# A change to a kernel

A Trainium2 kernel in raw Bass. Each change is traced through the code before it is run; then its result is given, and at the end why.

## The inputs

From the reference program:

~~~python
D_MODEL = 1024
BATCH = 1
SEQ = 512
DEPTH = 2
DEC_BATCH = 8
DEC_SEQ = 8
PAST_LEN = 256
PAGE_SIZE = 128
N_META = 16
N_EVEN = (DEPTH + 1) // 2
N_ODD = DEPTH // 2
A_HEAD_DIM = 64
A_HEADS = (D_MODEL // 2) // A_HEAD_DIM
A_KV_HEADS = 2
IDX_HEADS = 4
IDX_DIM = 64
TOPK_MAX = 256
META_BONUS = 1e30
Q_BLOCK = 128
ROPE_THETA = 500000.0
ROPE_FRAC = 4
DN_DK = 128
DN_DV = 128
DN_HEADS = (D_MODEL // 2) // DN_DV
CONV_W = 4
HG_DK = 128
HG_HEADS = D_MODEL // HG_DK
HG_DV = D_MODEL // HG_HEADS
CHUNK = 64
D_FF = 4 * D_MODEL
A_Q_W = A_HEADS * A_HEAD_DIM
A_KV_W = A_KV_HEADS * A_HEAD_DIM
IDX_Q_W = IDX_HEADS * IDX_DIM
DN_QK_W = DN_HEADS * DN_DK
DN_V_W = DN_HEADS * DN_DV
CONV_DIM = 2 * DN_QK_W + DN_V_W
EVEN_SPLITS = (A_Q_W, A_KV_W, A_KV_W, IDX_Q_W, IDX_DIM, IDX_HEADS, CONV_DIM, DN_HEADS, DN_HEADS, DN_V_W)
EVEN_IN = A_Q_W + 2 * A_KV_W + IDX_Q_W + IDX_DIM + IDX_HEADS + CONV_DIM + 2 * DN_HEADS + DN_V_W
EVEN_OUT = A_Q_W + DN_V_W
HG_F = HG_HEADS * HG_DK
~~~

The reference program's inputs, by name, type and shape:

~~~text
x_prompt: float32 [1, 512, 1024]
x_sample: float32 [8, 8, 1024]
cache_k: float32 [1, 20, 128, 2, 64]
cache_v: float32 [1, 20, 128, 2, 64]
cache_ik: float32 [1, 20, 128, 64]
state_conv: float32 [1, 8, 3, 1536]
state_delta: float32 [1, 8, 4, 128, 128]
state_hgrn: float32 [1, 8, 8, 128, 128]
page_table: int32 [8, 2]
meta: float32 [16, 1024]
ln_mix: float32 [2, 1024]
ln_ffn: float32 [2, 1024]
ln_final: float32 [1024]
w_in_e: float32 [1, 1024, 3148]
w_out_e: float32 [1, 1024, 1024]
dn_conv: float32 [1, 4, 1536]
dn_a_log: float32 [1, 4]
dn_dt_bias: float32 [1, 4]
dn_norm: float32 [1, 128]
w_in_o: float32 [1, 1024, 4096]
w_out_o: float32 [1, 1024, 1024]
hg_lb: float32 [2, 1024]
hg_norm: float32 [1, 128]
w_up: float32 [2, 1024, 4096]
w_down: float32 [2, 4096, 1024]
~~~

## The kernel

This version passes the check below. Parts that the changes do not touch are left out, as marked.

~~~python
from contextlib import ExitStack
import numpy as np
import concourse.bass as bass
from concourse import mybir
F32 = mybir.dt.float32
F32R = mybir.dt.float32r
I32 = mybir.dt.int32
ALU = mybir.AluOpType
ACT = mybir.ActivationFunctionType
AX = mybir.AxisListType
P = 128
D = 1024
KT = D // P
NS, QS = 8, 8
SAMP = NS * QS
META = 16
HEAD = SAMP + META
SEQ = 512
T = HEAD + SEQ
HALF = T // 2
NT = 1 + SEQ // P
PAST, PAGE = 256, 128
NPG = PAST // PAGE
NPOOL = 20
GROUP = 8
SLOTS = 4
A_HEADS, KVH, HD = 8, 2, 64
IDX_HEADS = 4
DNH = 4
HGH = 8
CONV_W = 4
NSEG = NS + 1
# ... lines 33 to 36 left out
U_EVEN, U_OUT_E, U_FFN, U_ODD, U_OUT_O = 24, 8, 64, 32, 8
VUNITS = 8
UNITS = U_EVEN + U_OUT_E + U_FFN + U_ODD + U_OUT_O + U_FFN
# ... lines 40 to 42 left out
ROWS = [HEAD] + [P] * (NT - 1)
COL0 = [0] + [HEAD + P * i for i in range(NT - 1)]
LEVELS = 7
HLEVELS = 6
HC = 64
# ... lines 48 to 62 left out
    cos, sin = np.ones((P, T)), np.zeros((P, T))
# ... lines 64 to 68 left out
    seg = np.full(P, -1)
# ... lines 70 to 109 left out
def hybrid_step(nc, x, consts, keep, at, w, wsmall, vecs, stconv, sdelta, shgrn, kpages, ikpages, vpages, ptab,
                y, krows, vrows, ikrows, convo_p, convo_s, delta_p, delta_s, hgrn_p, hgrn_s):
    ctx = ExitStack()
    with ctx:
        def sb(name, shape, dt=F32):
            return ctx.enter_context(nc.sbuf_tensor(name, shape, dt))
        def sem(name):
            return ctx.enter_context(nc.semaphore(name))
        ps = ctx.enter_context(nc.psum_tensor("ps", [P, 8, 512], F32))
# ... lines 119 to 123 left out
        x_lo, hid, _, wsp, x_hi = overlay(("x_lo", [P, KT, T], F32R), ("hid", [P, 2, GROUP, T], F32R),
                                          ("gap", [P, NARENA - NX - NSPLIT - 2 * GROUP * T], F32),
                                          ("wsp", [P, 2, 2, KT * P], F32R), ("x_hi", [P, KT, T], F32R))
# ... lines 127 to 131 left out
        vec = sb("vec", [P, vecs.shape[1]])
        sq = sb("sq", [P, 2, T])
        rn = sb("rn", [P, T])
# ... lines 135 to 138 left out
        def C(name):
            a, n = at[name]
            return cst[:, a:a + n]
        def region(a, *dims):
            n = int(np.prod(dims))
            assert a + n <= NARENA, (a, dims)
            v = arena[:, a:a + n]
            if len(dims) == 1:
                return v
            if len(dims) == 2:
                return v.rearrange("p (a b) -> p a b", a=dims[0])
            return v.rearrange("p (a b c) -> p a b c", a=dims[0], b=dims[1])
        V_LN = 0
        V_CONV = 40
        V_DN, V_HGN = 88, 89
# ... lines 154 to 156 left out
        lbv = sb("lbv", [P, 2, 8])
        proj = region(0, 24, T)
# ... lines 159 to 163 left out
        S = {}
        def sg(name):
            if name not in S:
                S[name] = sem(name)
            return S[name]
# ... lines 169 to 175 left out
            def link(ins, name=None):
                s_ = sg(name) if name else chain
                counts[s_.name] = counts.get(s_.name, 0) + 1
                ins.then_inc(s_, 1)
                eng.wait_ge(s_, counts[s_.name])
            return link
        dlink = linker(nc.vector, dve_chain)
        alink = linker(nc.scalar, act_chain)
# ... lines 184 to 214 left out
        def act_root(dst, sums, scale, bias, logs, roots):
            nc.scalar.activation(pairs(dst), sums, ACT.Ln, scale=scale, bias=bias).then_inc(sg(logs), 1)
            counts[logs] = counts.get(logs, 0) + 1
            nc.scalar.wait_ge(sg(logs), counts[logs])
            nc.scalar.activation(dst, dst, ACT.Exp, scale=-0.5).then_inc(sg(roots), 1)
# ... lines 220 to 225 left out
                    mm = nc.tensor.matmul(ps[:, 6 + e, 0:HALF], C("ones"), sq[:, k % 2, e * HALF:(e + 1) * HALF],
                                          start=(k == 0), stop=(k == KT - 1))
# ... lines 228 to 238 left out
        def act_x_hi(src, k, ready, n):
            nc.scalar.wait_ge(sg(ready), n)
            nc.scalar.activation(x_hi[:, k, :], src[:, k, :], ACT.Copy).then_inc(sg("x_hi"), 1)
        split_count = [0]
        def dve_x_lo(src, k):
            split_count[0] += 1
            nc.vector.wait_ge(sg("x_hi"), split_count[0])
            nc.vector.tensor_tensor(x_lo[:, k, :], src[:, k, :], x_hi[:, k, :].bitcast(F32), ALU.subtract)\
                .then_inc(sg("x_split"), 1)
# ... lines 248 to 286 left out
        def act_dense(groups, u0, dst, func, more=True):
# ... lines 288 to 373 left out
        G_BETA, G_G, G_IW, G_A, G_B, G_C, G_ED = range(7)
# ... lines 375 to 479 left out
                    mm = nc.tensor.matmul(ps[:, 2 * (n % 2) + e, 0:HALF], C("ones"),
                                          sq[:, n % 2, e * HALF:(e + 1) * HALF], start=True, stop=True)
# ... lines 482 to 487 left out
        xflat = xn.rearrange("p k t -> p (k t)")
# ... lines 489 to 494 left out
        X = [region(512 * t, 4, P) for t in range(NT)]
# ... lines 496 to 506 left out
        def bank(b, R=P, C_=P):
# ... lines 508 to 541 left out
                    mm = nc.tensor.transpose(bank(0, R)[:, hd], kT(hd, t), C("ident"))
# ... lines 543 to 668 left out
        sp_st = sb("sp_st", [P, 2, 4, P])
# ... lines 670 to 683 left out
                mm = nc.tensor.transpose(bank(1, HEAD)[:, hd], rT[:, hd, 0:HEAD], C("ident"))
# ... lines 685 to 690 left out
                        nc.tensor.matmul(bank(1, R)[:, hd], ct[:, 8 + hd, COL0[t]:COL0[t] + R], C("ident"),
                                         start=True, stop=False)
# ... lines 693 to 737 left out
        def act_gdn_scan():
            for t in range(NT):
# ... lines 740 to 747 left out
                for hd in range(DNH):
                    ins = nc.scalar.activation(vnew[0:R, hd, :], bank(2, R)[:, hd], ACT.Copy,
                                               scale=G(G_BETA)[0:R, t, hd:hd + 1])
                ins.then_inc(sg("sc_vn"), 1)
        def dve_gdn_scan(link):
# ... lines 753 to 755 left out
            for t in range(NT):
# ... lines 757 to 772 left out
                for hd in range(DNH):
                    ins = nc.vector.scalar_tensor_tensor(out=sp_st[:, (t + 1) % 2, hd, :], in0=sp_st[:, t % 2, hd, :],
# ... lines 775 to 779 left out
        def gate_norm(eng, nh, o, z, nv, tag, base_bank):
            if eng == "act":
                for n in range(nh):
                    if n == 0:
                        nc.scalar.wait_ge(*o["ready"])
                    if n >= 2:
                        nc.scalar.wait_ge(sg(tag + "_mm"), n - 1)
                    nc.scalar.activation(sq[:, n % 2, :], o["v"](n), ACT.Square).then_inc(sg(tag + "_sq"), 1)
                    nc.scalar.wait_ge(sg(tag + "_mm"), n + 1)
                    if n:
                        nc.scalar.wait_ge(sg(tag + "_x"), n)
                    act_root(rn[:, :], ps[:, base_bank:base_bank + 2, 0:HALF], 1.0 / P, C("eps"), tag + "_ln",
                             tag + "_rt")
                    if n:
                        act_x_hi(xn, KT - nh + n - 1, tag + "_out", n)
                act_x_hi(xn, KT - 1, tag + "_out", nh)
                return
            if eng == "pe":
                for n in range(nh):
                    nc.tensor.wait_ge(sg(tag + "_sq"), n + 1)
                    if n:
                        nc.tensor.wait_ge(sg(tag + "_ln"), n)
                    for e in range(2):
                        mm = nc.tensor.matmul(ps[:, base_bank + e, 0:HALF], C("ones"),
                                              sq[:, n % 2, e * HALF:(e + 1) * HALF], start=True, stop=True)
                    mm.then_inc(sg(tag + "_mm"), 1)
                return
            for n in range(nh):
                nc.vector.wait_ge(sg(tag + "_rt"), n + 1)
                dlink(nc.vector.scalar_tensor_tensor(out=o["v"](n), in0=o["v"](n), scalar=vec[:, nv:nv + 1],
                                                     in1=rn[:, :], op0=ALU.mult, op1=ALU.mult), tag + "_x")
                nc.vector.tensor_tensor(xn[:, KT - nh + n, :], o["v"](n), z(n), ALU.mult).then_inc(sg(tag + "_out"), 1)
                if n:
# ... lines 813 to 823 stand in the diff
        sc, wk, gt, eq, cum = [region(2608 + 512 * n, 512) for n in range(5)]
        rel = [region(2608 + 2560 + 512 * n, 512) for n in range(2)]
# ... lines 826 to 828 left out
        best = sb("best", [P, 8])
        cnt = sb("cnt", [P, 2])
        SEL = [(t, ROWS[t], P * t) for t in range(1, NT)] + [(0, SAMP, PAST + SAMP)]
        def pool_sample_queries():
# ... lines 833 to 837 left out
            for s in range(NS):
                c = slice(QS * s, QS * (s + 1))
                ins = nc.gpsimd.tensor_copy(iqpad[:, :, s, c], proj[:, IQ0:IQ0 + 2, c])
# ... lines 841 to 957 left out
        def pe_logits(n):
            it = ITEMS[n]
            W = width(it)
# ... lines 961 to 999 left out
                mm = nc.tensor.transpose(ps[0:K, tb, tc:tc + P], lm[n % 2][:, c:c + K], C("ident"))
# ... lines 1001 to 1040 left out
                    mm = nc.tensor.transpose(ps[:, 7, P * u:P * (u + 1)], on[:, P * u:P * (u + 1)], C("ident"))
            else:
                mm = nc.tensor.transpose(ps[0:HD, 7, 0:P], on[:, 0:HD], C("ident"))
# ... lines 1044 to 1059 left out
        def dve_attention(link):
            for n in range(len(ITEMS) + 2):
                if n < len(ITEMS):
                    it = ITEMS[n]
                    W = width(it)
# ... lines 1065 to 1073 left out
                if 1 <= n <= len(ITEMS):
# ... lines 1075 to 1081 left out
                    if it[0] == "p" and it[1] == 4:
                        ins = nc.vector.tensor_copy(pT[m % 2][:, 4, :], ps[:, 5, P:2 * P])
# ... lines 1084 to 1101 left out
        def act_attention():
            for n in range(len(ITEMS) + 2):
# ... lines 1104 to 1127 left out
                if n - 2 in DONE:
# ... lines 1129 to 1135 left out
                    for e in range(2):
                        if it[0] == "s":
                            g, a = it[1:]
                            src = ps[0:HD, 7, 0:P].rearrange("p (s h q) -> p h s q", s=4, h=4)[:, e::2]
                            dst = xn[HD * e:HD * (e + 1), 2 * g:2 * g + 2, 32 * a:32 * (a + 1)]\
                                .rearrange("p h (s q) -> p h s q", s=4)
                        else:
                            src = ps[0:HD, 7, 0:P].rearrange("p (h q) -> p h q", h=8)[:, e::2]
                            dst = xn[HD * e:HD * (e + 1), 0:4, SAMP:HEAD]
# ... lines 1145 to 1160 stand in the diff
        def pe_values5():
            for j in range(VUNITS):
                a, q = j // 4, j % 4
                nc.tensor.wait_ge(w_lo, Units.values + j + 1)
                nc.tensor.wait_ge(bank_free, Units.values + 2)
                wh, wl = wsp[:, j % 2, 0, :], wsp[:, j % 2, 1, :]
                for t in range(NT):
                    if a and q == 0 and v_bank(a, t) < NT:
                        nc.tensor.wait_ge(sg("v_out"), v_bank(a, t) + 1)
# ... lines 1170 to 1177 left out
        def act_values5():
            for j in range(VUNITS):
# ... lines 1180 to 1182 left out
                if q == 3:
                    nc.scalar.wait_ge(w_used, Units.values + j + 1)
                    for t in range(NT):
                        nc.scalar.activation(v5[0:ROWS[t], t, 512 * a:512 * (a + 1)], ps[0:ROWS[t], v_bank(a, t), :],
                                             ACT.Copy).then_inc(sg("v_out"), 1)
# ... lines 1188 to 1191 left out
        def blocks(v, l):
            b = 1 << l
            return v[:, FROM[l]:T].rearrange("p (n o b) -> p n o b", o=2, b=b)
        NL = HLEVELS + 1
        def ends(v):
            out = []
            for a, n, c in ((0, NS, QS), (SAMP, 1, META), (HEAD, SEQ // HC, HC)):
# ... lines 1199 to 1431 stand in the diff
                    sp.wait_ge(w_lo, SLOTS * i + (SLOTS * a + s + 1))
                    sp.dma_start(ring[:, s, :], w[SLOTS * i + (SLOTS * (a + 1) + s)]).then_inc(w_in[s], 16)
        block = ctx.enter_context(nc.Block())
        @block.sync
        def _(sp):
            sp.dma_start(h[:, :, :], x).then_inc(x_in, 16)
            for s in range(SLOTS):
                sp.dma_start(ring[:, s, :], w[s]).then_inc(w_in[s], 16)
            sp_weights(sp, 0, U_EVEN // SLOTS)
            sp.wait_ge(sg("pt_in"), 16)
            sp.wait_ge(w_used, U_EVEN)
            for s in range(NS):
                for g in range(NPG):
                    pg = sp.value_load(pt_sb[0:1, NPG * s + g:NPG * s + g + 1], min_val=0, max_val=NPOOL - 1)
                    c = slice(PAGE * g, PAGE * (g + 1))
                    sp.dma_start(kp[:, s, c], kpages[pg]).then_inc(sg("pages_in"), 16)
# ... lines 1448 to 1454 stand in the diff
            sp.wait_ge(sg("hs_out0"), 16 * (HGH // 2))
            sp.wait_ge(sg("hs_out1"), 16 * (HGH // 2))
            sp.wait_ge(sg("hp_out"), 16)
        @block.gpsimd
        def _(pool):
            pool.dma_start(pt_sb[:, :], ptab).then_inc(sg("pt_in"), 16)
            pool.wait_ge(w_used, U_EVEN)
# ... lines 1462 to 1480 left out
            pool.wait_ge(sg("sc_s"), NT)
            pool.dma_start(delta_s, st).then_inc(sg("state_out"), 16)
# ... lines 1483 to 1489 stand in the diff
            act.dma_start(vec[:, :], vecs).then_inc(const_in, 16)
            act.dma_start(wsm, wsmall).then_inc(small_in, 16)
# ... lines 1492 to 1511 left out
            gate_norm("act", DNH, O_E, z_e, V_DN, "ge", 6)
            act_out(Units.out_e)
            act_norm(1)
            act_ffn(0, Units.ffn0)
            act_norm(2)
            act.wait_ge(sg("state_out"), 32)
# ... lines 1518 to 1530 stand in the diff
            act_norm(4)
        @block.vector
        def _(dve):
            dve.wait_ge(const_in, 32)
            dlink(nc.vector.memset(mx[:, :], 0.0), "bank_free")
            dlink(nc.vector.memset(mx[:, :], 0.0), "bank_free")
# ... lines 1537 to 1557 left out
            dve_ffn(0, Units.ffn0)
            dve_norm(2, xn)
            dve_w_los(3, Units.odd)
            for j in range(VUNITS - 2):
                dve_w_lo(Units.values, VUNITS, 0, j + 2)
# ... lines 1563 to 1575 stand in the diff
            dve_norm(4, xn)
        @block.tensor
        def _(pe):
# ... lines 1579 to 1591 left out
            pe_dense(1, Units.out_e, 1)
            pe_norm(1)
            pe_ffn(0, Units.ffn0)
            pe_norm(2)
            pe_dense(3, Units.odd, 3)
# ... lines 1597 to 1604 stand in the diff
            pe_norm(4)
def unit_columns():
# ... lines 1607 to 1622 left out
def kernel(x_prompt, x_sample, cache_k, cache_v, cache_ik, state_conv, state_delta, state_hgrn, page_table,
# ... lines 1624 to 1627 left out
    A = np.asarray
# ... lines 1629 to 1641 left out
    lb = A(hg_lb)
# ... lines 1643 to 1647 left out
        cols(lb[0]), cols(lb[1])], axis=1)
    ins = {
# ... lines 1650 to 1672 left out
    for name, shape in outs.items():
# ... lines 1674 to 1693 left out
~~~

## The check

Each version is built for the chip and then run in the instruction-level simulator with its race detector on. The run must end, and the outputs must be finite and agree with the reference within bounds. A version can fail by a data race, a semaphore race, a deadlock, NaN or inf, wrong values, a read of memory that it has not written, or a refusal by the build. The simulator fills memory that was never written with NaN and refuses most reads of bytes that still belong to an earlier tile.

## Change 1, to the kernel above

~~~diff
--- before.py
+++ after.py
@@ -813,11 +813,8 @@
                     dve_x_lo(xn, KT - nh + n - 1)
             dve_x_lo(xn, KT - 1)
         O_E = {"ready": (sg("sc_ob"), NT), "v": lambda n: oT[:, n, :]}
-        O_O = {"ready": (sg("hp_ob"), SEQ // HC), "v": lambda n: region(0, HGH, T)[:, n, :]}
         def z_e(n):
             return proj[:, Z0 + n, :]
-        def z_o(n):
-            return proj[:, 16 + n, :]
         bias = [None] + [region(o, HEAD + P * i) for i, o in ((1, 0), (2, 208), (3, 544), (4, 1008))]
         sbias = region(1600, PAST + HEAD)
         ebias = region(1936, 2, PAST + HEAD)
@@ -1145,16 +1142,21 @@
                         ins = nc.scalar.activation(dst, src, ACT.Copy)
                     ins.then_inc(sg("mix_a"), 1)
         v5 = region(24 * T, NT, HGH * P)
-        kd5 = region(24 * T + 5120, NT, HGH * P)
-        at5 = region(24 * T + 10240, HGH, NT, P)
-        hmask = region(24 * T + 15360, NSEG, P)
+        HB = 24 * T + NT * HGH * P
+        at5 = [region(HB + NT * P * e, NT, P) for e in range(2)]
+        kd5 = region(HB + 2 * NT * P, NT, P)
+        hsp = region(HB + 3 * NT * P, SEQ // HC, P)
+        HC0 = HB + 3 * NT * P + SEQ // HC * P
+        hmask = region(HC0, NSEG, P)
+        kkall = region(HC0 + NSEG * P, HGH, T)
+        hst = [region(HC0 + NSEG * P + HGH * T + NS * P * e, NS, P) for e in range(2)]
+        qe = region(HC0 + NSEG * P + HGH * T + 2 * NS * P, T)
         xt = [xn[:, k, :] for k in range(KT)]
-        cb, lg, kk, dd, ee, kdT = xt[0], xt[1], xt[2], xt[3], (xt[4], xt[5]), xt[6]
+        cb, dd, ee, kdT = (xt[0], xt[1]), (xt[2], xt[3]), (xt[4], xt[5]), (xt[6], xt[7])
         xe = [sq[:, 0, :], sq[:, 1, :]]
-        hst = [xflat[:, 4 * T + 1024 * e:4 * T + 1024 * (e + 1)].rearrange("p (s c) -> p s c", s=NS) for e in range(2)]
-        hp_st = [xflat[:, 1024 * e:1024 * (e + 1)].rearrange("p (h c) -> p h c", h=HGH) for e in range(2)]
+        hp_fin = sp_st.rearrange("p a h c -> p (a h) c")
         oT5 = region(0, HGH, T)
-        ecl = sb("ecl", [P, HGH, NSEG + SEQ // HC])
+        ecl = sb("ecl", [P, 2, NSEG + SEQ // HC])
         FROM = [0, 0, 0, SAMP, HEAD, HEAD]
         def v_bank(a, t):
             return (NT * a + t) % 8
@@ -1199,233 +1201,302 @@
                 w_ = v[:, a:a + n * c].rearrange("p (n c) -> p n c", c=c)
                 out.append((w_, w_[:, :, c - 1:c]))
             return out
+        PERIODS = range(HGH + 2)
+        def dec_no(hd, l):
+            return NL * hd + 1 + l
         def act_hgrn():
             nc.scalar.wait_ge(sg("lb_diff"), 1)
-            alink(nc.scalar.activation(lbv[:, :, :], lbv[:, :, :], ACT.Sigmoid), "lb")
+            nc.scalar.wait_ge(sg("v_out"), 2 * NT)
+            nc.scalar.activation(lbv[:, :, :], lbv[:, :, :], ACT.Sigmoid).then_inc(sg("lb"), 1)
             for hd in range(HGH):
+                nc.scalar.activation(kkall[:, hd], proj[:, hd, :], ACT.Sigmoid, scale=-1.0)\
+                    .then_inc(sg("hg_sig"), 1)
+                nc.scalar.activation(proj[:, hd, :], proj[:, hd, :], ACT.Sigmoid).then_inc(sg("hg_sig"), 1)
+            nc.scalar.preload_act_table_set("natural_log_exp_and_others")
+            act_front_ln(0)
+            act_decay(dec_no(0, -1), 0)
+            for hd in PERIODS:
+                for l in range(NL):
+                    if hd < HGH and l < HLEVELS:
+                        act_decay(dec_no(hd, l), FROM[l])
+                    if 0 <= hd - 1 < HGH:
+                        act_hgrn_post(hd - 1, l)
+                    if l == 1 and 0 <= hd - 2:
+                        nc.scalar.wait_ge(sg("go_mm"), hd - 1)
+                        act_root(rn[:, :], ps[:, 6:8, 0:HALF], 1.0 / P, C("eps"), "go_ln", "go_rt")
+                    if l == 3 and hd + 1 < HGH:
+                        act_front_ln(hd + 1)
+                    if l == 5:
+                        if hd + 1 < HGH:
+                            act_decay(dec_no(hd + 1, -1), 0)
+                        if hd < HGH:
+                            if hd:
+                                nc.scalar.wait_ge(sg("hg_done"), hd)
+                            nc.scalar.activation(qe, cb[hd % 2], ACT.Exp).then_inc(sg("hg_qe"), 1)
+        def act_front_ln(hd):
+            nc.scalar.wait_ge(sg("hg_f"), hd + 1)
+            nc.scalar.activation(proj[:, hd, :], proj[:, hd, :], ACT.Ln).then_inc(sg("hg_ln"), 1)
+        def act_decay(i, a):
+            nc.scalar.wait_ge(sg("hg_dif"), i + 1)
+            if i >= 2:
+                nc.scalar.wait_ge(sg("hg_mul"), i - 1)
+            nc.scalar.activation(ee[i % 2][:, a:T], dd[i % 2][:, a:T], ACT.Exp).then_inc(sg("hg_exp"), 1)
+        def act_hgrn_post(hd, l):
+            if l == 0:
+                nc.scalar.wait_ge(sg("hg_kt"), hd + 1)
                 if hd:
-                    nc.scalar.wait_ge(sg("hg_done"), hd)
-                    nc.scalar.wait_ge(sg("hg_kdt"), hd)
-                nc.scalar.activation(kk, proj[:, hd, :], ACT.Sigmoid, scale=-1.0).then_inc(sg("hg_sig"), 1)
-                nc.scalar.activation(lg, proj[:, hd, :], ACT.Sigmoid).then_inc(sg("hg_sig"), 1)
-                nc.scalar.wait_ge(sg("hg_f"), hd + 1)
-                nc.scalar.activation(lg, lg, ACT.Ln).then_inc(sg("hg_ln"), 1)
-                for e in range(HLEVELS + 2):
-                    n = (HLEVELS + 2) * hd + e
-                    if e == 1:
-                        nc.scalar.wait_ge(sg("hg_cb"), hd + 1)
-                        nc.scalar.activation(lg, cb, ACT.Exp).then_inc(sg("hg_ecb"), 1)
-                        continue
-                    i = (HLEVELS + 1) * hd + (0 if e == 0 else e - 1)
-                    nc.scalar.wait_ge(sg("hg_dif"), i + 1)
-                    if i >= 2:
-                        nc.scalar.wait_ge(sg("hg_mul"), i - 1)
-                    a = 0 if e == 0 else FROM[e - 2]
-                    nc.scalar.activation(ee[i % 2][:, a:T], dd[:, a:T], ACT.Exp).then_inc(sg("hg_exp"), 1)
-                nc.scalar.wait_ge(sg("hg_kt"), hd + 1)
-                nc.scalar.activation(kd5[:, 1:NT, P * hd:P * (hd + 1)],
-                                     ps[:, 4, :].rearrange("p (t c) -> p t c", t=4), ACT.Copy)
-                nc.scalar.activation(kd5[0:HEAD, 0, P * hd:P * (hd + 1)], ps[0:HEAD, 5, 0:P], ACT.Copy)\
-                    .then_inc(sg("hg_kdt"), 1)
+                    nc.scalar.wait_ge(sg("hp_kv"), hd)
+                nc.scalar.activation(kd5[:, 1:NT, :], ps[:, 4, :].rearrange("p (t c) -> p t c", t=4), ACT.Copy)
+                nc.scalar.activation(kd5[0:HEAD, 0, :], ps[0:HEAD, 5, 0:P], ACT.Copy).then_inc(sg("hg_kdt"), 1)
+            if l == 2:
+                nc.scalar.wait_ge(sg("hs_o"), hd + 1)
+                nc.scalar.activation(oT5[:, hd, 0:HEAD], ps[:, 5, 0:HEAD], ACT.Copy).then_inc(sg("hs_ob"), 1)
+            if l == 6:
+                nc.scalar.wait_ge(sg("hp_o"), hd + 1)
+                nc.scalar.activation(oT5[:, hd, HEAD:T].rearrange("p (n o c) -> p o n c", o=2, c=HC),
+                                     ps[:, 4:6, 0:SEQ // 2].rearrange("p o (n c) -> p o n c", c=HC), ACT.Copy)\
+                    .then_inc(sg("hp_ob"), 1)
+                nc.scalar.wait_ge(sg("hp_ob"), hd + 1)
+                if hd:
+                    nc.scalar.wait_ge(sg("go_x"), hd)
+                nc.scalar.activation(rn[:, :], oT5[:, hd, :], ACT.Square).then_inc(sg("go_sq"), 1)
         def pool_hgrn():
-            nc.gpsimd.memset(at5, 0.0).then_inc(sg("hg_zero"), 1)
+            for e in range(2):
+                nc.gpsimd.memset(at5[e], 0.0).then_inc(sg("hg_zero"), 1)
+            pool_dif_end(0)
             for hd in range(HGH):
-                nc.gpsimd.wait_ge(sg("hg_cb"), hd + 1)
-                i = (HLEVELS + 1) * hd
-                if i:
-                    nc.gpsimd.wait_ge(sg("hg_exp"), i)
-                for (w_, l_), (o_, _) in zip(ends(cb), ends(dd)):
-                    ins = nc.gpsimd.tensor_tensor(o_, l_.to_broadcast(list(w_.shape)), w_, ALU.subtract)
-                ins.then_inc(sg("hg_dif"), 1)
                 for l in range(HLEVELS):
-                    nc.gpsimd.wait_ge(sg("hg_exp"), i + l + 1)
+                    i = dec_no(hd, l)
+                    nc.gpsimd.wait_ge(sg("hg_exp"), i - 1)
                     b = 1 << l
-                    c_, d_ = blocks(cb, l), blocks(dd, l)
+                    c_, d_ = blocks(cb[hd % 2], l), blocks(dd[i % 2], l)
                     mid = c_[:, :, 0, b - 1:b].to_broadcast([P, c_.shape[1], b])
                     nc.gpsimd.tensor_tensor(d_[:, :, 0, :], mid, c_[:, :, 0, :], ALU.subtract)
                     nc.gpsimd.tensor_tensor(d_[:, :, 1, :], c_[:, :, 1, :], mid, ALU.subtract)\
                         .then_inc(sg("hg_dif"), 1)
+                    if l == 3:
+                        if hd:
+                            nc.gpsimd.wait_ge(sg("hs_kv"), hd)
+                        nc.gpsimd.tensor_tensor(hmask[0:HEAD], v5[0:HEAD, 0:1, P * hd:P * (hd + 1)]
+                                                .to_broadcast([HEAD, NSEG, P]),
+                                                C("seg")[0:HEAD, :].rearrange("p (s o) -> p s o", o=1)
+                                                .to_broadcast([HEAD, NSEG, P]), ALU.mult).then_inc(sg("hs_vm"), 1)
+                if hd + 1 < HGH:
+                    pool_dif_end(hd + 1)
+        def pool_dif_end(hd):
+            i = dec_no(hd, -1)
+            nc.gpsimd.wait_ge(sg("hg_cb"), hd + 1)
+            if i >= 2:
+                nc.gpsimd.wait_ge(sg("hg_exp"), i - 1)
+            for (w_, l_), (o_, _) in zip(ends(cb[hd % 2]), ends(dd[i % 2])):
+                ins = nc.gpsimd.tensor_tensor(o_, l_.to_broadcast(list(w_.shape)), w_, ALU.subtract)
+            ins.then_inc(sg("hg_dif"), 1)
+        def dve_front_f(hd):
+            nc.vector.wait_ge(sg("hg_sig"), 2 * hd + 2)
+            nc.vector.tensor_scalar(kkall[:, hd], kkall[:, hd], lbv[:, 1, hd:hd + 1], None, ALU.mult)
+            nc.vector.tensor_scalar(proj[:, hd, :], proj[:, hd, :], lbv[:, 1, hd:hd + 1], lbv[:, 0, hd:hd + 1],
+                                    ALU.mult, ALU.add).then_inc(sg("hg_f"), 1)
+        def dve_front_scan(hd):
+            nc.vector.wait_ge(sg("hg_ln"), hd + 1)
+            if hd >= 2:
+                nc.vector.wait_ge(sg("hg_qe"), hd - 1)
+                nc.vector.wait_ge(sg("hg_dif"), NL * (hd - 1))
+            nc.vector.tensor_tensor_scan(cb[hd % 2], C("sin"), proj[:, hd, :], 0.0, ALU.mult, ALU.add)\
+                .then_inc(sg("hg_cb"), 1)
+        def dve_front_kd(hd):
+            i = dec_no(hd, -1)
+            nc.vector.wait_ge(sg("hg_exp"), i + 1)
+            nc.vector.wait_ge(sg("hg_f"), hd + 1)
+            if hd >= 2:
+                nc.vector.wait_ge(sg("hg_kt"), hd - 1)
+            nc.vector.tensor_tensor(kdT[hd % 2], kkall[:, hd], ee[i % 2], ALU.mult).then_inc(sg("hg_mul"), 1)
+        def dve_level(hd, l):
+            n, i = NL * hd + l, dec_no(hd, l)
+            nc.vector.wait_ge(sg("hg_exp"), i + 1)
+            if n >= 2:
+                nc.vector.wait_ge(sg("hg_g"), xe_reader(hd, l))
+            e_, x_ = blocks(ee[i % 2], l), blocks(xe[l % 2], l)
+            nc.vector.tensor_tensor(x_[:, :, 0, :], blocks(kkall[:, hd], l)[:, :, 0, :], e_[:, :, 0, :], ALU.mult)
+            nc.vector.tensor_tensor(x_[:, :, 1, :], blocks(proj[:, 8 + hd, :], l)[:, :, 1, :], e_[:, :, 1, :],
+                                    ALU.mult).then_inc(sg("hg_mul"), 1)
         def dve_hgrn(link):
-            nc.vector.wait_ge(sg("hg_zero"), 1)
+            nc.vector.wait_ge(sg("hg_zero"), 2)
             nc.vector.wait_ge(sg("lb"), 1)
             nc.vector.wait_ge(sg("keep_in"), 16)
-            for hd in range(HGH):
-                i = (HLEVELS + 1) * hd
-                q = proj[:, 8 + hd, :]
-                nc.vector.wait_ge(sg("hg_sig"), 2 * hd + 2)
-                nc.vector.tensor_scalar(kk, kk, lbv[:, 1, hd:hd + 1], None, ALU.mult)
-                link(nc.vector.tensor_scalar(lg, lg, lbv[:, 1, hd:hd + 1], lbv[:, 0, hd:hd + 1], ALU.mult, ALU.add),
-                     "hg_f")
-                nc.vector.wait_ge(sg("hg_ln"), hd + 1)
-                if hd:
-                    nc.vector.wait_ge(sg("hg_dif"), i)
-                link(nc.vector.tensor_tensor_scan(cb, C("sin"), lg, 0.0, ALU.mult, ALU.add), "hg_cb")
-                nc.vector.wait_ge(sg("hg_exp"), i + 1)
-                if hd:
-                    nc.vector.wait_ge(sg("hg_kt"), hd)
-                nc.vector.tensor_tensor(kdT, kk, ee[i % 2], ALU.mult).then_inc(sg("hg_mul"), 1)
-                for l in range(HLEVELS):
-                    n = NL * hd + l
-                    nc.vector.wait_ge(sg("hg_exp"), i + l + 2)
-                    if n >= 2:
-                        nc.vector.wait_ge(sg("hg_g"), xe_reader(hd, l))
-                    e_, x_ = blocks(ee[(i + l + 1) % 2], l), blocks(xe[l % 2], l)
-                    nc.vector.tensor_tensor(x_[:, :, 0, :], blocks(kk, l)[:, :, 0, :], e_[:, :, 0, :], ALU.mult)
-                    nc.vector.tensor_tensor(x_[:, :, 1, :], blocks(q, l)[:, :, 1, :], e_[:, :, 1, :], ALU.mult)\
-                        .then_inc(sg("hg_mul"), 1)
-                    if l:
+            nc.vector.wait_ge(sg("state_out"), 32)
+            dve_front_f(0)
+            dve_front_scan(0)
+            dve_front_kd(0)
+            for hd in PERIODS:
+                for l in range(NL):
+                    if hd < HGH and l < HLEVELS:
+                        dve_level(hd, l)
+                    p_, g_ = hd - 1, hd - 2
+                    post = 0 <= p_ < HGH
+                    if l == 3 and post:
+                        nc.vector.wait_ge(sg("hs_m"), p_ + 1)
+                        if hd < HGH:
+                            nc.vector.wait_ge(sg("hg_g"), NL * hd + 3)
+                        link(nc.vector.tensor_copy(hsp[:, 0, :], ps[:, meta_bank(p_), P:2 * P]), "hs_m0")
+                    if l == 0 and post:
+                        take(p_, HLEVELS)
+                        nc.vector.wait_ge(sg("hg_qe"), p_ + 1)
+                        q = proj[:, 8 + p_, :]
+                        nc.vector.tensor_tensor(q, q, qe, ALU.mult)
+                        a = 0
+                        for _, l_ in ends(qe):
+                            n = l_.shape[1]
+                            ins = nc.vector.tensor_copy(ecl[:, p_ % 2, a:a + n].rearrange("p (n o) -> p n o", o=1), l_)
+                            a += n
+                        link(ins, "hg_done")
+                    if l and hd < HGH:
                         take(hd, l - 1)
-                take(hd, HLEVELS - 1)
-                take(hd, HLEVELS)
-                nc.vector.wait_ge(sg("hg_ecb"), hd + 1)
-                link(nc.vector.tensor_tensor(q, q, lg, ALU.mult))
-                a = 0
-                for _, l_ in ends(lg):
-                    n = l_.shape[1]
-                    ins = nc.vector.tensor_copy(ecl[:, hd, a:a + n].rearrange("p (n o) -> p n o", o=1), l_)
-                    a += n
-                link(ins, "hg_done")
+                    if l == 1 and hd + 1 < HGH:
+                        dve_front_f(hd + 1)
+                    if l == 2 and 0 <= g_:
+                        o = oT5[:, g_, :]
+                        nc.vector.wait_ge(sg("go_rt"), g_ + 1)
+                        link(nc.vector.scalar_tensor_tensor(out=o, in0=o, scalar=vec[:, V_HGN:V_HGN + 1],
+                                                            in1=rn[:, :], op0=ALU.mult, op1=ALU.mult), "go_x")
+                        nc.vector.tensor_tensor(o, o, proj[:, 16 + g_, :], ALU.mult).then_inc(sg("go_out"), 1)
+                    if l == 3 and post:
+                        nc.vector.wait_ge(sg("hs_kv"), p_ + 1)
+                        for s in range(NS):
+                            st_ = hst[p_ % 2][:, s, :]
+                            ins = nc.vector.scalar_tensor_tensor(out=st_, in0=st_, scalar=ecl[:, p_ % 2, s:s + 1],
+                                                                 in1=ps[:, 6 + s // 4, P * (s % 4):P * (s % 4 + 1)],
+                                                                 op0=ALU.mult, op1=ALU.add)
+                        ins.then_inc(sg("hs_s"), 1)
+                    if l == 4 and hd + 1 < HGH:
+                        dve_front_scan(hd + 1)
+                    if l == 5 and post:
+                        nc.vector.wait_ge(sg("hp_kv"), p_ + 1)
+                        for c in range(SEQ // HC):
+                            dst = hsp[:, c + 1, :] if c + 1 < SEQ // HC else hp_fin[:, p_, :]
+                            link(nc.vector.scalar_tensor_tensor(
+                                out=dst, in0=hsp[:, c, :], scalar=ecl[:, p_ % 2, NSEG + c:NSEG + c + 1],
+                                in1=ps[:, 6 + c % 2, P * (c // 2):P * (c // 2 + 1)], op0=ALU.mult, op1=ALU.add), "hp_s")
+                    if l == 6 and hd + 1 < HGH:
+                        dve_front_kd(hd + 1)
         def xe_reader(hd, l):
             return NL * hd + l - 1 if l >= 2 else NL * (hd - 1) + HLEVELS - 1 + (l % 2)
         def take(hd, l):
             n = NL * hd + l
             m = C("ident" if l == HLEVELS else f"lev{l}").bitcast(I32)
             nc.vector.wait_ge(sg("hg_g"), n + 1)
+            if hd >= 2 and l == 0:
+                nc.vector.wait_ge(sg("hp_o"), hd - 1)
             b = 2 * (n % 2)
-            nc.vector.copy_predicated(at5[:, hd, 1:NT, :], m.rearrange("p (o c) -> p o c", o=1).to_broadcast([P, 4, P]),
-                                      ps[:, b, :].rearrange("p (t c) -> p t c", t=4))
+            a_ = at5[hd % 2]
+            ins = nc.vector.copy_predicated(a_[:, 1:NT, :], m.rearrange("p (o c) -> p o c", o=1)
+                                            .to_broadcast([P, 4, P]),
+                                            ps[:, b, :].rearrange("p (t c) -> p t c", t=4))
             r = slice(0, HEAD) if l < 3 or l == HLEVELS else slice(SAMP, HEAD)
             if l <= 3 or l == HLEVELS:
-                ins = nc.vector.copy_predicated(at5[r, hd, 0, r], m[r, r], ps[r, b + 1, r])
-                dlink(ins, "hg_take")
+                ins = nc.vector.copy_predicated(a_[r, 0, r], m[r, r], ps[r, b + 1, r])
+            dlink(ins, "hg_take")
+        def meta_bank(hd):
+            return 2 * ((NL * (hd + 1) + 2) % 2) + 1
+        def pe_level(hd, l):
+            n = NL * hd + l
+            if n >= 2:
+                nc.tensor.wait_ge(sg("hg_take"), n - 1)
+            if l == HLEVELS:
+                nc.tensor.wait_ge(sg("hg_f"), hd + 1)
             else:
-                dlink(nc.vector.memset(cnt[:, 0:1], 0.0), "hg_take")
+                nc.tensor.wait_ge(sg("hg_mul"), dec_no(hd, l) + 1)
+            b = 2 * (n % 2)
+            x_ = xe[l % 2]
+            for t in range(NT):
+                c = slice(COL0[t], COL0[t] + ROWS[t])
+                o = ps[0:HEAD, b + 1, 0:HEAD] if t == 0 else ps[:, b, P * (t - 1):P * t]
+                if l == HLEVELS:
+                    mm = nc.tensor.matmul(o, kkall[:, hd, c], proj[:, 8 + hd, c], start=True, stop=True)
+                elif t or l < 3:
+                    mm = nc.tensor.matmul(o, x_[:, c], x_[:, c], start=True, stop=True)
+                elif l == 3:
+                    c = slice(SAMP, HEAD)
+                    mm = nc.tensor.matmul(ps[c, b + 1, c], x_[:, c], x_[:, c], start=True, stop=True)
+            mm.then_inc(sg("hg_g"), 1)
         def pe_hgrn():
-            for hd in range(HGH):
+            for hd in PERIODS:
                 for l in range(NL):
-                    n = NL * hd + l
-                    i = (HLEVELS + 1) * hd
-                    if n >= 2:
-                        nc.tensor.wait_ge(sg("hg_take"), n - 1)
-                    nc.tensor.wait_ge(sg("hg_mul"), i + min(l + 2, HLEVELS + 1))
-                    b = 2 * (n % 2)
-                    x_ = xe[l % 2]
-                    for t in range(NT):
-                        c = slice(COL0[t], COL0[t] + ROWS[t])
-                        o = ps[0:HEAD, b + 1, 0:HEAD] if t == 0 else ps[:, b, P * (t - 1):P * t]
-                        if l == HLEVELS:
-                            mm = nc.tensor.matmul(o, kk[:, c], proj[:, 8 + hd, c], start=True, stop=True)
-                        elif t or l < 3:
-                            mm = nc.tensor.matmul(o, x_[:, c], x_[:, c], start=True, stop=True)
-                        elif l == 3:
-                            c = slice(SAMP, HEAD)
-                            mm = nc.tensor.matmul(ps[c, b + 1, c], x_[:, c], x_[:, c], start=True, stop=True)
-                    mm.then_inc(sg("hg_g"), 1)
-                    if l == 0:
-                        if hd:
-                            nc.tensor.wait_ge(sg("hg_kdt"), hd)
-                        for t in range(NT):
-                            c = slice(COL0[t], COL0[t] + ROWS[t])
-                            o = ps[0:HEAD, 5, 0:P] if t == 0 else ps[:, 4, P * (t - 1):P * t]
-                            mm = nc.tensor.transpose(o, kdT[:, c], C("ident"))
-                        mm.then_inc(sg("hg_kt"), 1)
-        def pe_hgrn_scan():
-            nc.tensor.wait_ge(sg("hg_done"), HGH)
-            nc.tensor.wait_ge(sg("hg_kdt"), HGH)
-            for hd in range(HGH):
+                    p_ = hd - 1
+                    post = 0 <= p_ < HGH
+                    if l == 2 and post:
+                        nc.tensor.wait_ge(sg("hg_kdt"), p_ + 1)
+                        nc.tensor.wait_ge(sg("hs_vm"), p_ + 1)
+                        nc.tensor.wait_ge(sg("hg_take"), min(NL * hd + 1, NL * HGH))
+                        nc.tensor.matmul(ps[:, meta_bank(p_), P:2 * P], kd5[0:HEAD, 0, :], hmask[0:HEAD, NS, :],
+                                         start=True, stop=True).then_inc(sg("hs_m"), 1)
+                    if hd < HGH:
+                        pe_level(hd, l)
+                    if l == 0 and 0 <= hd - 2:
+                        nc.tensor.wait_ge(sg("go_sq"), hd - 1)
+                        for e in range(2):
+                            mm = nc.tensor.matmul(ps[:, 6 + e, 0:HALF], C("ones"), rn[:, e * HALF:(e + 1) * HALF],
+                                                  start=True, stop=True)
+                        mm.then_inc(sg("go_mm"), 1)
+                    if post:
+                        pe_hgrn_post(p_, l)
+        def pe_hgrn_post(hd, l):
+            vh = slice(P * hd, P * (hd + 1))
+            if l == 0:
+                if hd:
+                    nc.tensor.wait_ge(sg("hp_ob"), hd)
+                    nc.tensor.wait_ge(sg("hs_ob"), hd)
+                for t in range(NT):
+                    c = slice(COL0[t], COL0[t] + ROWS[t])
+                    o = ps[0:HEAD, 5, 0:P] if t == 0 else ps[:, 4, P * (t - 1):P * t]
+                    mm = nc.tensor.transpose(o, kdT[hd % 2][:, c], C("ident"))
+                mm.then_inc(sg("hg_kt"), 1)
+            if l == 1:
+                nc.tensor.wait_ge(sg("hg_kdt"), hd + 1)
+                nc.tensor.wait_ge(sg("hg_done"), hd + 1)
                 nc.tensor.wait_ge(sg("hs_in" + str(hd % 2)), 16 * (hd // 2 + 1))
-                if hd:
-                    nc.tensor.wait_ge(sg("hs_ob"), hd)
-                o = ps[:, 0, 0:HEAD]
                 for s in range(NS):
                     c = slice(QS * s, QS * (s + 1))
-                    nc.tensor.matmul(ps[:, 0, c], hst[hd % 2][:, s, :], proj[:, 8 + hd, c], start=(s == 0),
+                    nc.tensor.matmul(ps[:, 5, c], hst[hd % 2][:, s, :], proj[:, 8 + hd, c], start=(s == 0),
                                      stop=False, skip_group_check=True)
-                mm = nc.tensor.matmul(o, v5[0:HEAD, 0, P * hd:P * (hd + 1)], at5[0:HEAD, hd, 0, 0:HEAD],
-                                      start=False, stop=True, skip_group_check=True)
-                mm.then_inc(sg("hs_o"), 1)
-                nc.tensor.wait_ge(sg("hs_vm"), hd + 1)
+                nc.tensor.matmul(ps[:, 5, 0:HEAD], v5[0:HEAD, 0, vh], at5[hd % 2][0:HEAD, 0, 0:HEAD],
+                                 start=False, stop=True, skip_group_check=True).then_inc(sg("hs_o"), 1)
+            if l == 2:
                 if hd:
-                    nc.tensor.wait_ge(sg("hs_s"), hd)
-                for b, (a, n) in enumerate(((0, 4), (4, 4), (8, 1))):
-                    mm = nc.tensor.matmul(ps[:, 1 + b, 0:n * P], kd5[0:HEAD, 0, P * hd:P * (hd + 1)],
-                                          hmask[0:HEAD, a:a + n, :].rearrange("p s c -> p (s c)"),
+                    nc.tensor.wait_ge(sg("go_ln"), hd)
+                for b in range(2):
+                    mm = nc.tensor.matmul(ps[:, 6 + b, :], kd5[0:HEAD, 0, :],
+                                          hmask[0:HEAD, 4 * b:4 * b + 4, :].rearrange("p s c -> p (s c)"),
                                           start=True, stop=True)
                 mm.then_inc(sg("hs_kv"), 1)
-            nc.tensor.wait_ge(sg("hs_ob"), HGH)
-            nc.tensor.wait_ge(sg("hs_s"), HGH)
-            for c in range(SEQ // HC):
-                t, r = 1 + c // 2, slice(HC * (c % 2), HC * (c % 2) + HC)
-                c0 = HEAD + HC * c
-                kv = 2 + 2 * (c % 2)
-                if c >= 2:
-                    nc.tensor.wait_ge(sg("hp_s"), c - 1)
-                for hd in range(HGH):
-                    mm = nc.tensor.matmul(ps[:, kv + hd // 4, P * (hd % 4):P * (hd % 4 + 1)],
-                                          kd5[r, t, P * hd:P * (hd + 1)], v5[r, t, P * hd:P * (hd + 1)],
+            if l == 4:
+                nc.tensor.wait_ge(sg("hs_s"), hd + 1)
+                for c in range(SEQ // HC):
+                    t, r = 1 + c // 2, slice(HC * (c % 2), HC * (c % 2) + HC)
+                    mm = nc.tensor.matmul(ps[:, 6 + c % 2, P * (c // 2):P * (c // 2 + 1)], kd5[r, t, :], v5[r, t, vh],
                                           start=True, stop=True)
                 mm.then_inc(sg("hp_kv"), 1)
-                if c:
-                    nc.tensor.wait_ge(sg("hp_s"), c)
-                if c >= 2:
-                    nc.tensor.wait_ge(sg("hp_ob"), c - 1)
-                for hd in range(HGH):
-                    o = ps[:, c % 2, HC * hd:HC * (hd + 1)]
-                    nc.tensor.matmul(o, v5[r, t, P * hd:P * (hd + 1)], at5[r, hd, t, r], start=True, stop=False)
-                    mm = nc.tensor.matmul(o, hp_st[c % 2][:, hd, :], proj[:, 8 + hd, c0:c0 + HC],
+            if l == 6:
+                nc.tensor.wait_ge(sg("hs_ob"), hd + 1)
+                nc.tensor.wait_ge(sg("hp_s"), SEQ // HC * (hd + 1) - 1)
+                for c in range(SEQ // HC):
+                    t, r = 1 + c // 2, slice(HC * (c % 2), HC * (c % 2) + HC)
+                    o = ps[:, 4 + c % 2, HC * (c // 2):HC * (c // 2 + 1)]
+                    nc.tensor.matmul(o, v5[r, t, vh], at5[hd % 2][r, t, r], start=True, stop=False)
+                    mm = nc.tensor.matmul(o, hsp[:, c, :], proj[:, 8 + hd, HEAD + HC * c:HEAD + HC * (c + 1)],
                                           start=False, stop=True)
                 mm.then_inc(sg("hp_o"), 1)
-        def pool_hgrn_scan():
-            for hd in range(HGH):
-                if hd == 0:
-                    nc.gpsimd.wait_ge(sg("hg_done"), HGH)
-                    nc.gpsimd.wait_ge(sg("hg_kt"), HGH)
+        def sp_hgrn_states(sp):
+            sp.wait_ge(sg("v_out"), 2 * NT)
+            for hd in range(HGH + 2):
                 if hd >= 2:
-                    nc.gpsimd.wait_ge(sg("hs_out" + str(hd % 2)), 16 * (hd // 2))
-                nc.gpsimd.dma_start(hst[hd % 2], shgrn[:, hd]).then_inc(sg("hs_in" + str(hd % 2)), 16)
-                if hd:
-                    nc.gpsimd.wait_ge(sg("hs_kv"), hd)
-                nc.gpsimd.tensor_tensor(hmask[0:HEAD], v5[0:HEAD, 0:1, P * hd:P * (hd + 1)]
-                                        .to_broadcast([HEAD, NSEG, P]),
-                                        C("seg")[0:HEAD, :].rearrange("p (s o) -> p s o", o=1)
-                                        .to_broadcast([HEAD, NSEG, P]), ALU.mult).then_inc(sg("hs_vm"), 1)
-                if hd:
-                    pool_state_out(hd - 1)
-            pool_state_out(HGH - 1)
-            nc.gpsimd.wait_ge(sg("hp_s"), SEQ // HC)
-            nc.gpsimd.dma_start(hgrn_p, hp_st[0]).then_inc(sg("hp_out"), 16)
-        def pool_state_out(hd):
-            nc.gpsimd.wait_ge(sg("hs_s"), hd + 1)
-            nc.gpsimd.dma_start(hgrn_s[:, hd], hst[hd % 2]).then_inc(sg("hs_out" + str(hd % 2)), 16)
-        def dve_hgrn_scan(link):
-            for hd in range(HGH):
-                nc.vector.wait_ge(sg("hs_kv"), hd + 1)
-                for s in range(NS):
-                    nc.vector.scalar_tensor_tensor(out=hst[hd % 2][:, s, :], in0=hst[hd % 2][:, s, :],
-                                                   scalar=ecl[:, hd, s:s + 1],
-                                                   in1=ps[:, 1 + s // 4, P * (s % 4):P * (s % 4 + 1)],
-                                                   op0=ALU.mult, op1=ALU.add)
-                link(nc.vector.tensor_copy(hp_st[0][:, hd, :], ps[:, 3, 0:P]), "hs_s")
-            for c in range(SEQ // HC):
-                nc.vector.wait_ge(sg("hp_kv"), c + 1)
-                if c:
-                    nc.vector.wait_ge(sg("hp_o"), c)
-                kv = 2 + 2 * (c % 2)
-                for hd in range(HGH):
-                    ins = nc.vector.scalar_tensor_tensor(out=hp_st[(c + 1) % 2][:, hd, :], in0=hp_st[c % 2][:, hd, :],
-                                                         scalar=ecl[:, hd, NSEG + c:NSEG + c + 1],
-                                                         in1=ps[:, kv + hd // 4, P * (hd % 4):P * (hd % 4 + 1)],
-                                                         op0=ALU.mult, op1=ALU.add)
-                link(ins, "hp_s")
-        def act_hgrn_scan():
-            for hd in range(HGH):
-                nc.scalar.wait_ge(sg("hs_o"), hd + 1)
-                nc.scalar.activation(oT5[:, hd, 0:HEAD], ps[:, 0, 0:HEAD], ACT.Copy).then_inc(sg("hs_ob"), 1)
-            for c in range(SEQ // HC):
-                nc.scalar.wait_ge(sg("hp_o"), c + 1)
-                nc.scalar.activation(oT5[:, :, HEAD + HC * c:HEAD + HC * (c + 1)],
-                                     ps[:, c % 2, :].rearrange("p (h c) -> p h c", h=HGH), ACT.Copy)\
-                    .then_inc(sg("hp_ob"), 1)
+                    sp.wait_ge(sg("hs_s"), hd - 1)
+                    sp.dma_start(hgrn_s[:, hd - 2], hst[hd % 2]).then_inc(sg("hs_out" + str(hd % 2)), 16)
+                if hd < HGH:
+                    if hd >= 2:
+                        sp.wait_ge(sg("hs_out" + str(hd % 2)), 16 * (hd // 2))
+                    sp.dma_start(hst[hd % 2], shgrn[:, hd]).then_inc(sg("hs_in" + str(hd % 2)), 16)
+            sp.wait_ge(sg("hp_s"), SEQ // HC * HGH)
+            sp.dma_start(hgrn_p, hp_fin).then_inc(sg("hp_out"), 16)
         def sp_weights(sp, a, b):
             with sp.Fori(0, b - a) as i:
                 for s in range(SLOTS):
@@ -1448,7 +1519,9 @@
                     for b in (0, HD):
                         sp.dma_start(ikp[b:b + HD, s, c], ikpages[pg]).then_inc(sg("pages_in"), 16)
                     sp.dma_start(vp[:, NPG * s + g, :], vpages[pg]).then_inc(sg("pages_in"), 16)
-            sp_weights(sp, U_EVEN // SLOTS, UNITS // SLOTS - 1)
+            sp_weights(sp, U_EVEN // SLOTS, Units.out_o // SLOTS)
+            sp_hgrn_states(sp)
+            sp_weights(sp, Units.out_o // SLOTS, UNITS // SLOTS - 1)
             sp.wait_ge(sg("x_f"), 5 * KT)
             sp.dma_start(y, xn[:, :, :]).then_inc(sg("y_out"), 16)
             sp.wait_ge(sg("y_out"), 16)
@@ -1483,7 +1556,6 @@
             pool.dma_start(delta_p, sp_st[:, NT % 2]).then_inc(sg("state_out"), 16)
             pool.wait_ge(sg("v_out"), 2 * NT)
             pool_hgrn()
-            pool_hgrn_scan()
         @block.scalar
         def _(act):
             act.dma_start(cst[:, :], consts).then_inc(const_in, 16)
@@ -1518,13 +1590,14 @@
             act_dense(1, Units.odd, proj, ACT.Copy)
             act_dense(2, Units.odd + 8, region(8 * T, 16, T), ACT.Silu)
             act_values5()
-            act.wait_ge(sg("v_out"), 2 * NT)
             act_hgrn()
-            act_hgrn_scan()
-            act.wait_ge(sg("hp_ob"), SEQ // HC)
+            act.wait_ge(sg("go_mm"), HGH)
             act_w_hi(Units.out_o, GROUP, 0, 0)
             act_w_hi(Units.out_o, GROUP, 0, 1)
-            gate_norm("act", HGH, O_O, z_o, V_HGN, "go", 6)
+            act.wait_ge(sg("hs_out0"), 16 * (HGH // 2))
+            act.wait_ge(sg("hs_out1"), 16 * (HGH // 2))
+            for k in range(KT):
+                act_x_hi(oT5, k, "go_out", k + 1)
             act_out(Units.out_o)
             act_norm(3)
             act_ffn(1, Units.ffn1, more=False)
@@ -1563,13 +1636,10 @@
             lower_bounds()
             dve.wait_ge(sg("v_out"), 2 * NT)
             dve_hgrn(dlink)
-            dve_hgrn_scan(dlink)
-            dve.wait_ge(sg("hs_out0"), 16 * (HGH // 2))
-            dve.wait_ge(sg("hs_out1"), 16 * (HGH // 2))
-            dve.wait_ge(sg("hp_out"), 16)
             dve_w_lo(Units.out_o, GROUP, 0, 0)
             dve_w_lo(Units.out_o, GROUP, 0, 1)
-            gate_norm("dve", HGH, O_O, z_o, V_HGN, "go", 6)
+            for k in range(KT):
+                dve_x_lo(oT5, k)
             dve_out(Units.out_o)
             dve_norm(3, xn)
             dve_ffn(1, Units.ffn1, more=False)
@@ -1597,8 +1667,6 @@
             pe_values5()
             pe.wait_ge(sg("v_out"), 2 * NT)
             pe_hgrn()
-            pe_hgrn_scan()
-            gate_norm("pe", HGH, O_O, z_o, V_HGN, "go", 6)
             pe_dense(1, Units.out_o, 4)
             pe_norm(3)
             pe_ffn(1, Units.ffn1)
~~~

### Trace

1. The diff, hunk by hunk.
 - O_O and z_o are removed.
 - The arena is laid out again: `at5` and `hst` in pairs, one-head `kd5`, `hsp`, `kkall`, `qe`. `cb`, `dd`, `kdT` become pairs in `xn`. `hp_fin` views `sp_st`, and `ecl` holds two heads.
 - The HGRN front, levels, state scan and gate norm are merged into `PERIODS` 0..9. PSUM banks: 0-3 levels, 4-5 transposes and outputs, 6-7 states and norm sums.
 - `sp_hgrn_states` moves the state DMAs to SP, between two weight ranges.
 - Pool loses `pool_hgrn_scan`. ACT, DVE and PE tails lose gate_norm, and x_hi/x_lo now read `oT5`.

2. Arena size. T = 16+64+512 = 592. HB = 14208+5120 = 19328. `at5` takes 1280, `kd5` 640, `hsp` 1024, so HC0 = 22272. `hmask` ends at 23424, `kkall` at 28160, `hst` at 30208, `qe` at 30800. The old `hmask` ended at 24*592+15360+1152 = 30720. NARENA's line is left out, so `assert a + n <= NARENA` cannot be decided for the extra 80 words. `ecl` shrinks from 8*17 to 2*17 words. No verdict rests here.

3. Do the first writes into the new areas meet earlier users? ACT waits `v_out >= 2*NT` before `kkall`; SP waits the same before the `hst` load; Pool waits it before `at5`. DVE waits `state_out >= 32` before writing `hp_fin`, whose bytes are `sp_st`. These areas are entered in order.

4. Decay pipeline. `dec_no(0,-1)=0`, `dec_no(0,0)=1`, `dec_no(7,5)=55`. Pool produces difference 0 after `hg_cb>=1`, then 1..6, then 7 = `dec_no(1,-1)` after `hg_cb>=2`. ACT consumes 0, 1..6, and 7 at l=5. The scan for head 1 comes at DVE l=4, needing `hg_ln>=2` from ACT l=3. No cycle shows there. ee slot i%2 is protected by `hg_mul>=i-1`, dd slot by `hg_exp>=i-1`.

5. Is `cb[hd%2]` overwritten early? At hd=2 the scan waits `hg_qe>=1` and `hg_dif>=7`, which covers Pool's differences 0..6 of head 0. This closes.

6. Banks 4-5 for head p. Transposes wait `hp_ob>=p` and `hs_ob>=p`. `hg_kdt` precedes the sample output in bank 5, and `hs_ob>=p+1` precedes `hp_o`'s writes. ACT's reads are all behind PE counts. This closes for p=0, 3 and 7.

7. `hsp[:,0]` is rewritten by DVE at l=3 after `hs_m>=p+1`. PE issues `hs_m` for p after `hp_o` of p-1, and the Trainium skill's TensorE page states that MATMULs start and complete in program order, so the old reads are done. The meta columns P:2P of bank 1 or 3 are read by DVE under `hs_m0`; DVE also waits `hg_g>=NL*hd+3` before that read, which makes PE's level-2 write complete, and PE's later level in that bank waits on takes that DVE performs afterwards.

8. Banks 6-7, users in order for head p: `hs_kv` (PE, period p+1, l=2), DVE's state update (`hs_s`), `hp_kv` (PE, l=4, after `hs_s>=p+1`), DVE's chain of eight steps at l=5, then the norm sum `ps[:, 6 + e, 0:HALF]` (PE, period p+2, l=0), then ACT's Ln (`go_ln`). The next `hs_kv` waits `go_ln>=p`. Question: what orders the norm sum after the chain's last read?

9. The last chain step, c=7, reads `ps[:, 7, 384:512]` and increments `hp_s` to 8(p+1). PE's output step waits `hp_s, SEQ // HC * (hd + 1) - 1`, which is 8(p+1)-1: steps c=0..6 only. That is enough for `hsp[:,7]`, but not for c=7's PSUM read. `go_mm` waits `go_sq>=p+1`; ACT's Square follows `hp_ob`, which follows `hp_o`, which follows that same 8(p+1)-1. Its other wait, `go_x>=p`, is met by DVE at l=2, before l=5.

10. Does another PE wait supply the order? In period hd=p+2 with hd<8, `pe_level(hd,0)` comes first and waits `hg_take>=7*hd-1`. For hd=2 that is 13, take (1,5), which DVE makes at l=6 of period 1, after the chain of p=0. For hd=7 it is 48, take (6,5), again after the chain of p=5. The suspicion closes for p=0..5.

11. The end differs. In period 8, `if hd < HGH` skips `pe_level`. PE's last level wait is in period 7, l=6: n=55, `hg_take>=54`, take (7,4). DVE makes that take at l=5 before it enters the `l == 5 and post` block. So PE may reach `go_mm` for head 6 knowing `hp_s>=55`, with nothing requiring 56. The matmul with e=1 writes bank 7 while DVE's c=7 read of bank 7 may be unfinished.

12. Head 7 in period 9. PE waited `hg_take>=56` in period 8, but take (7,6) is made by DVE at l=0 of that period, before the chain. `hp_o` needs `hp_s>=63`; `go_mm` needs `go_sq>=8`. Again c=7, which reaches 64, is not covered. `sp_hgrn_states` waits for 64, but PE does not wait on its result before this matmul.

13. Do different columns excuse it? The norm sum writes columns 0..295, c=7 reads 384..511, so the bytes are disjoint. The Trainium skill's PSUM page says that a TensorE write and a VectorE read of one bank and quadrant collide even at disjoint columns, and that guarding must be by bank. For c=6 the read is in bank 6 and is covered. Hence bank 7 has an unordered pair for heads 6 and 7.

14. How narrow is the window? Between `hp_s`=55 and the norm sum stand sixteen matmuls, an ACT copy and an ACT Square, against a single 128-column DVE operation. A real overlap is unlikely, so a check by time alone could miss it; a check by semaphore order would see it.

15. Remaining places. ACT's `act_w_hi` after `go_mm>=8` may write over `hsp[:,7]`, depending on the left-out arena placement, and c=7's read of it is likewise unordered. `hs_out` is waited before `x_hi`, and each `act_x_hi` waits `go_out>=k+1`. SP's second weight range starts after the states; its first already loads units out_o..out_o+3, so the first `act_w_hi` calls do not hang on it. `rn` is passed by `go_x`, `go_sq`, `go_mm`, `go_rt` in order.

16. Weighing. Values and counts trace correctly and no cycle appears. The faults left are of order: bank 7 in periods 8 and 9, present in the dependency graph on every schedule though rarely an overlap in time, then possibly the split-weight area over `hsp`. The arena assertion remains undecided. The expected result is a data race report on bank 7, with a pass possible only if the detector goes by overlap in time or by bytes.

Verdict before the run: it fails with a data race (chance of passing: 32 in 100).

### Result

The version failed with a data race.

~~~text
PsumBankConflict: PSUM bank conflict (core 0): PE WRITE(ps) and the earlier DVE READ(ps) both use PSUM bank 7, partitions 0-31, and nothing orders them: the earlier instruction is DVE instruction #1345 and engine PE is only synchronized with DVE instructions through #1344.
Prior Instruction I-5547 : DVE TensorScalarPtr wait:S[hp_s]>=55 out=[dt.float32@sp_st_set+768:[[1024, 128], [1, 128]]] in=[dt.float32@arena_set+22144:[[31040, 128], [1, 128]], dt.float32@ecl_set+16:[[34, 128], [1, 1]], dt.float32@ps_set+3968:[[4096, 128], [1, 128]]] op0=AluOpType.mult reverse0=False op1=AluOpType.add reverse1=False apply_transpose=False is_tensor_scalar_addr=False is_scalar_tensor_tensor=True is_tensor_tensor_scan=False negate_second_output=False  update:S[hp_s]++1
Current Instruction I-10829 :  PE Matmult out=[dt.float32@ps_set+3584:[[4096, 128], [1, 296]]] in=[dt.float32@rn_set+296:[[592, 128], [1, 296]], dt.float32@cst_set+128:[[3772, 128], [1, 128]]] start_tensor_calc=True stop_tensor_calc=True tile_size=(128, 128) tile_position=(0, 0)  update:S[go_mm]++1
~~~

## Trying a fix

Steps 9 to 12 found it: `hp_s` 55 still leaves head 6's eighth chain read, DVE #1345, beyond #1344; the bank 7 `go_mm` write I-10829 overtakes it. Head 7 repeats this. PE must wait for all eight steps before its norm sum.

~~~diff
--- before.py
+++ after.py
@@ -1434,4 +1434,5 @@
                     if l == 0 and 0 <= hd - 2:
                         nc.tensor.wait_ge(sg("go_sq"), hd - 1)
+                        nc.tensor.wait_ge(sg("hp_s"), SEQ // HC * (hd - 1))
                         for e in range(2):
                             mm = nc.tensor.matmul(ps[:, 6 + e, 0:HALF], C("ones"), rn[:, e * HALF:(e + 1) * HALF],
~~~

Periods 8 and 9 now wait for `hp_s` 56 and 64, covering both open reads. DVE makes these steps in the preceding period from `hp_kv` already issued, so no cycle arises. The wait before `go_mm` also orders ACT's later `act_w_hi` after the read of `hsp[:,7]`. The main risk is another ordering or value fault hidden by the first report, particularly around the arena overlays in left-out lines. Chance of passing: 80 in 100.

The patched version passed the check.

The pass confirms that the added `hp_s` wait cures the fault, though not on a chip, where the patched version was not run. The cause's "overtakes" is too strong: the message says that "nothing orders them", not that the write came first. Dropping the `- 1` from the output step's wait would also order both heads, but would hold the output matmuls for the eighth step. The chosen place gives up only a possible overlap of the norm sum with that step.

## Why change 1 failed

The rule, from the message and the Trainium skill's PSUM page, goes by bank and quadrant. Before the change the state products used banks 1 to 5 and the norm sums banks 6 and 7, so the two never met in a bank.

An overlap on a chip would raise PSUM_COLLISION and can spoil the read. The work between makes one unlikely; this was not run on a chip.

The trace in hindsight. The true cause was reached. Steps 11 and 13 decided it, and both hold. Step 8 is off by one in a side remark: after head p the next `hs_kv` is head p+1's, and it waits for `go_ln` at p+1, not p, so it is ordered after ACT's Ln of head p.

The message settles two doubts: the detector goes by semaphore order, and the arena row is 31040 words against the 30800 at which the new areas end, so the assertion left open in step 2 holds. Step 12's head 7 case has the same cause; the run stopped at head 6, and the patched version orders it by 64.

Step 15's suspicion, `act_w_hi` over `hsp[:,7]`, rested on left-out placement lines. In the patched version `go_mm` reaching 8 implies that `hp_s` reached 64, so that read is ordered whatever the placement.

To carry over. When a software pipeline shares PSUM banks across stages, check each bank reuse again in the drain periods, where a guard such as `if hd < HGH` removes the waits that ordered it. A wait of count minus one that suffices for a buffer may leave the last PSUM read uncovered.
